# A change to a kernel

A Trainium2 kernel in Tile. Each change is traced through the code before it is run; then its result is given, and at the end why.

## The inputs

From the reference program:

~~~python
D_MODEL = 2048
BATCH = 1
SEQ = 256
DEPTH = 1
D_MIX = D_MODEL
D_SSM = D_MIX // 2
D_ATTN = D_MIX - D_SSM
HEAD_DIM = 64
N_HEADS = D_ATTN // HEAD_DIM
SSM_GROUP = 16
N_SSM_GROUPS = D_SSM // SSM_GROUP
SSM_STATE = 64
DILATIONS = ((128, 1), (512, 4), (2048, 16))
D_FF = ((8 * D_MODEL // 3 + 127) // 128) * 128
DT_MIN = 0.001
DT_MAX = 0.1
EPS = 1e-6
NEG_INF = -1e30
kernel_name = "hymba_s5_longnet_macaron_block"
_first_inputs = setup_inputs
_narrow_inputs = setup_inputs
~~~

The reference program's inputs, by name, type and shape:

~~~text
x: float32 [1, 256, 2048]
ffn1_norm: float32 [1, 2048]
ffn1_w_gate: float32 [1, 2048, 5504]
ffn1_w_up: float32 [1, 2048, 5504]
ffn1_w_down: float32 [1, 5504, 2048]
mix_norm: float32 [1, 2048]
w_in: float32 [1, 2048, 4096]
ssm_log_dt: float32 [1, 64]
ssm_a_re: float32 [1, 64, 64]
ssm_a_im: float32 [1, 64, 64]
ssm_b_re: float32 [1, 64, 64, 16]
ssm_b_im: float32 [1, 64, 64, 16]
ssm_c_re: float32 [1, 64, 16, 64]
ssm_c_im: float32 [1, 64, 16, 64]
ssm_d: float32 [1, 64, 16]
ssm_w_glu: float32 [1, 1024, 1024]
ssm_b_glu: float32 [1, 1024]
ssm_out_norm: float32 [1, 1024]
attn_out_norm: float32 [1, 1024]
w_out: float32 [1, 2048, 2048]
ffn2_norm: float32 [1, 2048]
ffn2_w_gate: float32 [1, 2048, 5504]
ffn2_w_up: float32 [1, 2048, 5504]
ffn2_w_down: float32 [1, 5504, 2048]
final_norm: float32 [2048]
~~~

## The kernel

This version passes the check below.

~~~python
import math
from collections import deque
from contextlib import ExitStack
from functools import partial
import concourse.bass as bass
import concourse.tile as tile
from concourse import mybir
F32 = mybir.dt.float32
F32R = mybir.dt.float32r
AF = mybir.ActivationFunctionType
ALU = mybir.AluOpType
PSUM = bass.MemoryType.PSUM
DRAM = bass.MemoryType.DRAM
P = 128
D_MODEL = 2048
SEQ = 256
D_FF = 5504
D_SSM = 1024
D_ATTN = 1024
EPS = 1e-6
NTB = 2
FCH = [(i * 512, min(512, D_FF - i * 512)) for i in range((D_FF + 511) // 512)]
NSLOT = 32
GROUP = ((0, 2), (3, 1))
class Layer:
    def __init__(self, ctx, tc, ins, out):
        self.tc, self.nc, self.t, self.out = tc, tc.nc, ins, out
        pool = lambda name, bufs, **kw: ctx.enter_context(tc.tile_pool(name=name, bufs=bufs, **kw))
        self.const = pool("const", 1)
        self.wpool = pool("weights", 2)
        self.slots = pool("slots", NSLOT)
        self.work = pool("work", 2)
        self.psum = pool("psum", 1, space=PSUM)
        self.dram = pool("scratch", 1, space=DRAM)
        self.n = 0
        self.later = deque()
        self.soon = deque()
        self.fetch = None
    def name(self, s):
        self.n += 1
        return f"{s}_{self.n}"
    def slot(self, shape, dt=F32, s="sl"):
        return self.slots.tile(shape, dt, tag="slot", name=self.name(s))
    def acc(self, s="acc"):
        return self.psum.tile([P, 512], F32, tag="acc", bufs=4, name=self.name(s))
    def trp(self, s="tr"):
        return self.psum.tile([P, 512], F32, tag="tr", bufs=4, name=self.name(s))
    def tmp(self, shape, tag, bufs, dt=F32):
        return self.work.tile(shape, dt, tag=tag, bufs=bufs, name=self.name(tag))
    def wraw(self, w, r0, nk, c0, n, step=4):
        raw = self.wpool.tile([P, 4, 512], F32, tag="wraw", bufs=3, name=self.name("wraw"))
        for k in range(0, nk, step):
            m = min(step, nk - k)
            self.nc.sync.dma_start(
                raw[:, k : k + m, :n],
                w[r0 + k * P : r0 + (k + m) * P, c0 : c0 + n].rearrange("(k p) n -> p k n", p=P),
            )
        return raw
    def halves(self, raw):
        nc = self.nc
        _, nk, n = raw.shape
        hi = self.wpool.tile([P, 2, 512], F32R, tag="whi", bufs=4, name=self.name("whi"))
        lo = self.wpool.tile([P, 2, 512], F32R, tag="wlo", bufs=4, name=self.name("wlo"))
        nc.scalar.activation(hi[:, :nk, :n], raw, AF.Copy)
        nc.vector.tensor_sub(lo[:, :nk, :n], raw, hi[:, :nk, :n].bitcast(F32))
        return hi, lo
    def mm3(self, out, xh, xl, wh, wl, first, last):
        nc = self.nc
        nc.tensor.matmul(out, xh, wh, start=first, stop=False)
        nc.tensor.matmul(out, xh, wl, start=False, stop=False)
        nc.tensor.matmul(out, xl, wh, start=False, stop=last)
    def product(self, accs, xT, w, r0, nkt, c0, n):
        for k0 in range(0, nkt, 4):
            nk = min(4, nkt - k0)
            raw = self.wraw(w, r0 + k0 * P, nk, c0, n, 2 if self.fetch is not None and k0 == 0 else 4)
            if self.fetch is not None:
                self.fetch(k0 // 4 + 1)
            xh, xl = xT[k0 // 4]
            for kk in range(0, nk, 2):
                n2 = min(2, nk - kk)
                wh, wl = self.halves(raw[:, kk : kk + n2, :n])
                for k in range(n2):
                    for tb in range(NTB):
                        ts = slice(tb * P, (tb + 1) * P)
                        self.mm3(
                            accs[tb][:, :n], xh[:, kk + k, ts], xl[:, kk + k, ts], wh[:, k, :n], wl[:, k, :n],
                            k0 + kk + k == 0, k0 + kk + k == nkt - 1,
                        )
                while self.soon and k0 + kk >= 2:
                    self.soon.popleft()()
                self.step()
    def pair(self):
        return self.slot([P, 4, SEQ], F32R, "xh"), self.slot([P, 4, SEQ], F32R, "xl")
    def transpose_split(self, pair, src, tb, nt, gain=None):
        nc = self.nc
        hi, lo = pair
        ps = self.trp()
        for k in range(nt):
            nc.tensor.transpose(ps[:, k * P : (k + 1) * P], src[:, k * P : (k + 1) * P], self.ident)
        ts = slice(tb * P, (tb + 1) * P)
        if gain is None:
            psv = ps[:, : nt * P].rearrange("p (k t) -> p k t", t=P)
            nc.scalar.activation(hi[:, :nt, ts], psv, AF.Copy)
            nc.vector.tensor_sub(lo[:, :nt, ts], psv, hi[:, :nt, ts].bitcast(F32))
        else:
            for k in range(nt):
                pk = ps[:, k * P : (k + 1) * P]
                nc.scalar.activation(hi[:, k, ts], pk, AF.Copy, scale=gain[:, k : k + 1])
                nc.vector.scalar_tensor_tensor(
                    lo[:, k, ts], pk, gain[:, k : k + 1], hi[:, k, ts].bitcast(F32),
                    op0=ALU.mult, op1=ALU.subtract,
                )
    def stat(self, nchunk):
        return [
            self.tmp([P, nchunk], "stat", 6) for _ in range(NTB)
        ]
    def square(self, stat, c, src, n):
        junk = self.tmp([P, 512], "junk", 1, mybir.dt.bfloat16)
        self.nc.scalar.activation(junk[:, :n], src, AF.Square, accum_out=stat[:, c : c + 1])
    def rstd(self, stat, nchunk, dim):
        nc = self.nc
        r = self.tmp([P, 1], "rstd", 6)
        nc.vector.tensor_reduce(r, stat[:, :nchunk], axis=mybir.AxisListType.X, op=ALU.add)
        nc.vector.tensor_scalar(r, r, 1.0 / dim, EPS, op0=ALU.mult, op1=ALU.add)
        nc.gpsimd.tensor_tensor(r, r, self.mhalf, op=ALU.pow)
        return r
    def gain_rows(self, g, n):
        row = self.slot([16, P], s="gainrow")[:n]
        self.nc.scalar.dma_start(row, g.rearrange("o (k p) -> (o k) p", p=P))
        return row
    def gain_columns(self, row):
        nc = self.nc
        n = row.shape[0]
        ps = self.trp()
        nc.tensor.transpose(ps[:, :n], row, self.ident[:n, :n])
        col = self.const.tile([P, n], F32, name=self.name("gain"))
        nc.vector.tensor_copy(col, ps[:, :n])
        return col
    def step(self):
        while self.later:
            try:
                next(self.later[0])
                return
            except StopIteration:
                self.later.popleft()
    def finish_later(self):
        while self.later:
            self.step()
    def setup(self):
        nc, t = self.nc, self.t
        self.h = self.const.tile([P, NTB, D_MODEL], F32, name="h")
        self.ident = self.const.tile([P, P], F32, name="ident")
        nc.scalar.dma_start(self.ident, t["mask"][:, 3 * P : 4 * P])
        self.even = self.const.tile([P, 3], F32, name="even")
        nc.gpsimd.dma_start(self.even, t["mask"][:, 4 * P :])
        self.mhalf = self.even[:, 2:3]
        self.g_ffn1 = self.const.tile([P, 16], F32, name="g_ffn1")
        nc.scalar.dma_start(self.g_ffn1, t["ffn1_norm"].rearrange("o (k p) -> p (o k)", p=P))
        self.xT = [None] * 4
        self.st = self.stat(4)
        def fetch(c):
            if c > 3 or self.xT[c] is not None:
                return
            cs = slice(c * 512, (c + 1) * 512)
            for tb in range(NTB):
                nc.sync.dma_start(
                    self.h[:, tb, cs], t["x"][0, tb * P : (tb + 1) * P, cs].rearrange("(a j) d -> j a d", j=4)
                )
            self.finish_chunk(c, self.g_ffn1)
        self.r = None
        fetch(0)
        self.fetch = fetch
    def finish_chunk(self, c, gain):
        self.xT[c] = pair = self.pair()
        hs = [self.h[:, tb, c * 512 : (c + 1) * 512] for tb in range(NTB)]
        def transposes():
            for tb in range(NTB):
                self.transpose_split(pair, hs[tb], tb, 4, gain[:, 4 * c : 4 * c + 4])
        if self.r is None:
            transposes()
        else:
            self.soon.append(transposes)
        def squares():
            for tb in range(NTB):
                self.square(self.st[tb], c, hs[tb], 512)
        if self.r is None:
            self.soon.append(squares)
        else:
            squares()
    def norms(self):
        self.r = [self.rstd(self.st[tb], 4, D_MODEL) for tb in range(NTB)]
    def ffn(self, wg, wu, wd, finish):
        nc = self.nc
        gT = []
        for ci, (c0, n) in enumerate(FCH):
            G = [self.acc("g") for _ in range(NTB)]
            self.product(G, self.xT, wg, 0, 16, c0, n)
            U = [self.acc("u") for _ in range(NTB)]
            self.product(U, self.xT, wu, 0, 16, c0, n)
            if self.fetch is not None:
                self.fetch = None
                self.norms()
            pair = self.pair()
            gT.append(pair)
            for tb in range(NTB):
                s = self.tmp([P, 512], "silu", 2)
                nc.scalar.activation(s[:, :n], G[tb][:, :n], AF.Silu, scale=self.r[tb])
                nc.vector.scalar_tensor_tensor(
                    s[:, :n], U[tb][:, :n], self.r[tb], s[:, :n], op0=ALU.mult, op1=ALU.mult
                )
                self.soon.append(partial(self.transpose_split, pair, s, tb, n // P))
        self.xT = [None] * 4
        self.st = self.stat(4)
        for c in range(4):
            Y = [self.acc("y") for _ in range(NTB)]
            self.product(Y, gT, wd, 0, D_FF // P, c * 512, 512)
            for tb in range(NTB):
                hs = self.h[:, tb, c * 512 : (c + 1) * 512]
                nc.vector.scalar_tensor_tensor(hs, Y[tb], 0.5, hs, op0=ALU.mult, op1=ALU.add)
            finish(c)
    def ffn1(self):
        t = self.t
        self.later.append(self.prepare())
        self.ffn(t["ffn1_w_gate"][0], t["ffn1_w_up"][0], t["ffn1_w_down"][0],
                 lambda c: self.finish_chunk(c, self.g_mix))
        self.norms()
    def cmul(self, *args):
        for _ in self.cmuls(*args):
            pass
    def cmuls(self, ore, oim, ar, ai, br, bi, t, every=1):
        v = self.nc.vector
        ops = [
            partial(v.tensor_mul, t[0], ar, br), partial(v.tensor_mul, t[1], ai, bi),
            partial(v.tensor_sub, ore, t[0], t[1]),
            partial(v.tensor_mul, t[2], ar, bi), partial(v.tensor_mul, t[3], ai, br),
            partial(v.tensor_add, oim, t[2], t[3]),
        ]
        for i, op in enumerate(ops):
            op()
            if i % every == every - 1:
                yield
    def horner(self, out, x, coef):
        v = self.nc.vector
        v.tensor_scalar(out, x, coef[-1], None, op0=ALU.mult)
        for c in reversed(coef[:-1]):
            v.scalar_tensor_tensor(out, out, c, x, op0=ALU.add, op1=ALU.mult)
    def round_to_int(self, out, x, scale):
        v = self.nc.vector
        magic = 12582912.0
        v.tensor_scalar(out, x, scale, magic, op0=ALU.mult, op1=ALU.add)
        v.tensor_scalar(out, out, -magic, None, op0=ALU.add)
    def exp(self, out, x, k, r, ki):
        v = self.nc.vector
        v.tensor_scalar(r, x, -87.0, 88.0, op0=ALU.max, op1=ALU.min)
        self.round_to_int(k, r, 1.4426950408889634)
        v.scalar_tensor_tensor(r, k, -0.693359375, r, op0=ALU.mult, op1=ALU.add)
        v.scalar_tensor_tensor(r, k, 2.12194440054690583e-4, r, op0=ALU.mult, op1=ALU.add)
        self.horner(out, r, [1.0 / math.factorial(i) for i in range(1, 9)])
        yield
        v.tensor_scalar(k, k, 127.0, 8388608.0, op0=ALU.add, op1=ALU.mult)
        v.tensor_copy(ki, k)
        v.scalar_tensor_tensor(out, out, 1.0, ki.bitcast(F32), op0=ALU.add, op1=ALU.mult)
    def ssm_powers(self):
        nc, t, v = self.nc, self.t, self.nc.vector
        NB = 32
        rows = self.slot([NB, 3, P], s="arow")
        ld = self.slot([NB, 2], s="ldt")
        for x in range(2):
            for f in range(2):
                k = GROUP[x][f]
                for i, nm in enumerate(("ssm_a_re", "ssm_a_im")):
                    nc.gpsimd.dma_start(rows[x::2, i, f * 64 : f * 64 + 64],
                                        t[nm][0].rearrange("(b k) p -> k b p", k=4)[k])
                nc.gpsimd.dma_start(ld[x::2, f : f + 1], t["ssm_log_dt"][0].rearrange("(b k o) -> k b o", k=4, o=1)[k])
        v.tensor_copy(
            rows[:, 2, :].rearrange("b (g p) -> b g p", g=2), ld.unsqueeze(2).to_broadcast([NB, 2, 64])
        )
        yield
        ps = self.trp()
        for i in range(3):
            nc.tensor.transpose(ps[:, i * NB : (i + 1) * NB], rows[:, i, :], self.ident[:NB, :NB])
        w = self.slot([P, 27, NB], s="par")
        wi = self.slot([P, NB], mybir.dt.int32, s="pari")
        v.tensor_copy(w[:, 0:3, :], ps[:, : 3 * NB].rearrange("p (i b) -> p i b", b=NB))
        W = [w[:, i, :] for i in range(27)]
        lr, li, ldt, dt, mag, th, k, x, x2, sn, cs = W[:11]
        T = W[11:15]
        yield from self.exp(dt, ldt, k, x, wi)
        yield
        v.tensor_mul(x2, lr, dt)
        yield from self.exp(mag, x2, k, x, wi)
        yield
        v.tensor_mul(th, li, dt)
        self.round_to_int(k, th, 1.0 / (2.0 * math.pi))
        c1, c2 = 6.28125, 0.0019350051879882812
        c3 = 2.0 * math.pi - c1 - c2
        for c in (c1, c2, c3):
            v.scalar_tensor_tensor(th, k, -c, th, op0=ALU.mult, op1=ALU.add)
        v.tensor_scalar(x, th, 0.5, None, op0=ALU.mult)
        v.tensor_mul(x2, x, x)
        yield
        self.horner(sn, x2, [(-1.0) ** i / math.factorial(2 * i + 1) for i in range(1, 7)])
        v.scalar_tensor_tensor(sn, sn, 1.0, x, op0=ALU.add, op1=ALU.mult)
        yield
        self.horner(cs, x2, [(-1.0) ** i / math.factorial(2 * i) for i in range(1, 8)])
        v.tensor_scalar(cs, cs, 1.0, None, op0=ALU.add)
        er, ei = W[15], W[16]
        v.scalar_tensor_tensor(ei, sn, 2.0, cs, op0=ALU.mult, op1=ALU.mult)
        v.tensor_mul(er, sn, sn)
        v.tensor_scalar(er, er, -2.0, 1.0, op0=ALU.mult, op1=ALU.add)
        yield
        pw = self.slot([P, 2, 9, NB], s="pow")
        self.pw = pw
        L = [(pw[:, 0, i, :], pw[:, 1, i, :]) for i in range(5)]
        v.memset(L[0][0], 1.0)
        v.memset(L[0][1], 0.0)
        v.tensor_mul(L[1][0], mag, er)
        v.tensor_mul(L[1][1], mag, ei)
        self.cmul(*L[2], *L[1], *L[1], T)
        self.cmul(*L[3], *L[2], *L[1], T)
        self.cmul(*L[4], *L[2], *L[2], T)
        yield
        for i in range(4):
            nc.scalar.activation(pw[:, :, 5 + i], pw[:, :, 3 - i], AF.Copy)
        yield
        nr, den, fr, fi = W[17:21]
        v.tensor_scalar(nr, L[1][0], -1.0, None, op0=ALU.add)
        v.tensor_mul(T[0], lr, lr)
        v.tensor_mul(T[1], li, li)
        v.tensor_add(den, T[0], T[1])
        v.reciprocal(den, den)
        v.tensor_mul(T[0], nr, lr)
        v.tensor_mul(T[1], L[1][1], li)
        v.tensor_add(fr, T[0], T[1])
        v.tensor_mul(fr, fr, den)
        v.tensor_mul(T[0], L[1][1], lr)
        v.tensor_mul(T[1], nr, li)
        v.tensor_sub(fi, T[0], T[1])
        v.tensor_mul(fi, fi, den)
        yield
        b = self.slot([P, 2, NB, 16], s="b")
        bb = self.slot([P, 2, NB, 16], s="bb")
        self.bb = bb
        for i, nm in enumerate(("ssm_b_re", "ssm_b_im")):
            for x in range(2):
                for f in range(2):
                    nc.gpsimd.dma_start(b[f * 64 : f * 64 + 64, i, x::2],
                                        t[nm][0].rearrange("(b k) p h -> k p b h", k=4)[GROUP[x][f]])
        tt = [self.slot([P, 2, NB, 16], s="tb") for _ in range(2)]
        bc = lambda a: a.unsqueeze(2).to_broadcast([P, NB, 16])
        yield from self.cmuls(bb[:, 0], bb[:, 1], bc(fr), bc(fi), b[:, 0], b[:, 1],
                              [tt[0][:, 0], tt[0][:, 1], tt[1][:, 0], tt[1][:, 1]])
        v.tensor_mul(mag, mag, mag)
        v.tensor_mul(mag, mag, mag)
        for i, src in ((23, er), (24, ei), (25, mag)):
            nc.scalar.activation(W[i][:64], src[:64], AF.Copy)
            for x in range(2):
                nc.scalar.activation(W[i][64:, x::2], src[64:, 1 - x :: 2], AF.Copy)
        er, ei, mag = W[23:26]
        for ct in range(8):
            dec = self.slot([P, 4, 64], s="dec")
            nc.gpsimd.memset(dec[:, :, 0:1], 0.0)
            nc.scalar.activation(
                dec[:, :, 1:], mag[:, 4 * ct : 4 * ct + 4].unsqueeze(2).to_broadcast([P, 4, 63]), AF.Copy
            )
            nc.gpsimd.dma_start(self.sE[ct][:, 2], dec)
        yield
        E = [[self.slot([P, 16, 64], s="E") for _ in range(2)] for _ in range(2)]
        et = [self.slot([P, 2, 16, 32], s="et") for _ in range(2)]
        def squared(e, o):
            v.tensor_mul(T[0], e[1], e[1])
            v.tensor_scalar(o[0], T[0], -2.0, 1.0, op0=ALU.mult, op1=ALU.add)
            v.scalar_tensor_tensor(o[1], e[1], 2.0, e[0], op0=ALU.mult, op1=ALU.mult)
        def unit(e):
            v.tensor_mul(T[0], e[0], e[0])
            v.tensor_mul(T[1], e[1], e[1])
            v.tensor_add(T[0], T[0], T[1])
            v.tensor_scalar(T[0], T[0], -0.5, 1.5, op0=ALU.mult, op1=ALU.add)
            v.tensor_mul(e[0], e[0], T[0])
            v.tensor_mul(e[1], e[1], T[0])
        e, o = (er, ei), (W[21], W[22])
        for _ in range(2):
            squared(e, o)
            e, o = o, e
            unit(e)
        yield
        for hf in range(2):
            v.memset(E[0][hf][:, :, 0:1], 1.0)
            v.memset(E[1][hf][:, :, 0:1], 0.0)
        m = 1
        while m < 64:
            for hf in range(2):
                bs = slice(16 * hf, 16 * hf + 16)
                bc = lambda a: a[:, bs].unsqueeze(2).to_broadcast([P, 16, m])
                Er, Ei = E[0][hf], E[1][hf]
                tm = [et[0][:, 0, :, :m], et[0][:, 1, :, :m], et[1][:, 0, :, :m], et[1][:, 1, :, :m]]
                turn = self.cmuls(Er[:, :, m : 2 * m], Ei[:, :, m : 2 * m], Er[:, :, :m], Ei[:, :, :m],
                                  bc(e[0]), bc(e[1]), tm, max(1, min(6, 16 // m)))
                yield from turn
            if m < 32:
                squared(e, o)
                e, o = o, e
                unit(e)
            m *= 2
        for ct in range(8):
            for i in range(2):
                nc.gpsimd.dma_start(self.sE[ct][:, i], E[i][ct // 4][:, 4 * (ct % 4) : 4 * (ct % 4) + 4, :])
    def group_load(self, ct):
        cx = self.slot([P, 640], s="cin")
        cin = cx[:, :256].rearrange("q (i d p) -> q i d p", i=2, d=2)
        for i, nm in enumerate(("ssm_c_re", "ssm_c_im")):
            src = self.t[nm][0].rearrange("g h p -> (g h) p")[ct * P : (ct + 1) * P]
            for d in range(2):
                self.nc.gpsimd.dma_start(cin[:, i, d, :], src)
        return cx
    def ssm_groups(self):
        nc, v = self.nc, self.nc.vector
        cx = self.group_load(0)
        for ct in range(8):
            cin = cx[:, :256].rearrange("q (i d p) -> q i d p", i=2, d=2)
            cd = cx[:, 256:512].rearrange("s (i r x f h) -> s i r x f h", i=2, r=2, x=2, f=2)
            cc = cx[:, 512:640].rearrange("s (i b h) -> s i b h", i=2, b=4)
            nc.gpsimd.memset(cx[:, 256:512], 0.0)
            ps = self.trp()
            for i in range(2):
                nc.tensor.transpose(
                    ps[:, i * P : (i + 1) * P], cin[:, i].rearrange("q d p -> q (d p)"), self.ident
                )
            pv = ps[:, : 2 * P].rearrange("s (i r k h) -> s i r k h", i=2, r=2, k=4)
            for i, sign in enumerate((1.0, -1.0)):
                nc.scalar.activation(cd[:64, i, :, :, 0, :], pv[:64, i, :, 0::3, :], AF.Copy, scale=sign)
                for x in range(2):
                    nc.scalar.activation(cd[64:, i, :, x, 1, :], pv[64:, i, :, 2 - x, :], AF.Copy, scale=sign)
            if ct < 7:
                nxt = self.group_load(ct + 1)
            cdv = cx[:, 256:512].rearrange("s (n f h) -> s n f h", f=2, h=16)
            v.tensor_add(cc.rearrange("s i b h -> s (i b) h"), cdv[:, :, 0, :], cdv[:, :, 1, :])
            def powered(mre, mim, k0, signs):
                tt = self.slot([P, 4, 256], s="tt")
                def product(t, power, m):
                    for r in range(2):
                        bs = slice(4 * ct + 2 * r, 4 * ct + 2 * r + 2)
                        v.tensor_mul(
                            tt[:, t, r * P : (r + 1) * P].rearrange("s (j x h) -> s x j h", j=4, x=2),
                            self.pw[:, power, k0 : k0 + 4, bs].rearrange("s k b -> s b k").unsqueeze(3)
                            .to_broadcast([P, 2, 4, 16]),
                            m[:, 2 * r : 2 * r + 2].unsqueeze(2).to_broadcast([P, 2, 4, 16]),
                        )
                product(0, 0, mre)
                product(1, 1, mim)
                v.tensor_tensor(tt[:, 0], tt[:, 0], tt[:, 1], op=signs[0])
                yield tt
                product(2, 0, mim)
                product(3, 1, mre)
                v.tensor_tensor(tt[:, 2], tt[:, 2], tt[:, 3], op=signs[1])
                yield tt
            bs = slice(4 * ct, 4 * ct + 4)
            for tb in powered(self.bb[:, 0, bs], self.bb[:, 1, bs], 5, (ALU.subtract, ALU.add)):
                yield
            C4 = self.slot([P, 2, 4, P], s="C4")
            nc.gpsimd.memset(C4.rearrange("s i b x -> s (i b x)"), 0.0)
            for tc in powered(cc[:, 0], cc[:, 1], 1, (ALU.add, ALU.subtract)):
                yield
            c4 = C4.rearrange("s i (r w) (j x h) -> s i r w j x h", w=2, x=2, h=16)
            for i in range(2):
                ti = tc[:, 2 * i].rearrange("s (r j x h) -> s r j x h", r=2, j=4, x=2)
                for f in range(2):
                    fs = slice(64 * f, 64 * f + 64)
                    for w in range(2):
                        x = w ^ f
                        nc.scalar.activation(c4[fs, i, :, w, :, x, :], ti[fs, :, :, x, :], AF.Copy)
            nc.gpsimd.dma_start(self.sC[ct], C4)
            BT = self.slot([P, 2, 4, P], s="BT")
            ps = self.trp()
            for i in range(2):
                for r in range(2):
                    o = (2 * i + r) * P
                    nc.tensor.transpose(ps[:, o : o + P], tb[:, 2 * i, r * P : (r + 1) * P], self.ident)
            bv = BT.rearrange("q i (r w) (f p) -> q (i r) w f p", w=2, f=2)
            pv = ps.rearrange("q (n f p) -> q n f p", f=2, p=64)
            for w in range(2):
                for f in range(2):
                    x = w ^ f
                    nc.scalar.activation(bv[:, :, w, f, :], pv[:, :, f, :], AF.Copy, scale=self.even[:, x : x + 1])
            nc.gpsimd.dma_start(self.sB[ct], BT)
            ps = self.trp()
            for r in range(2):
                for i in range(2):
                    nc.tensor.matmul(
                        ps[:, r * 64 : (r + 1) * 64], tb[:, 2 * i, r * P : (r + 1) * P],
                        cx[:, 256 + i * P + r * 64 : 256 + i * P + r * 64 + 64], start=i == 0, stop=i == 1,
                    )
            v.tensor_copy(self.H[:, 2 * ct : 2 * ct + 2], ps[:, :P].rearrange("q (r c) -> q r c", r=2))
            cx = nxt
    def ssm_direct(self):
        nc, t, v = self.nc, self.t, self.nc.vector
        q = slice(96, 128)
        d = self.slot([P, 16, 2], s="d")
        for x in range(2):
            for f in range(2):
                nc.gpsimd.dma_start(
                    d[96 + 16 * x : 112 + 16 * x, :, f : f + 1],
                    t["ssm_d"].rearrange("o (b k) h -> k h b o", k=4)[GROUP[x][f]],
                )
        yield
        dm = self.slot([P, 16, 64], s="dm")
        Hv = self.H.rearrange("q b (x f h) -> q b x f h", x=2, f=2)
        dv = dm.rearrange("q b (x f h) -> q b x f h", x=2, f=2)
        eye = self.ident[q, q].rearrange("q (x h) -> q x h", x=2).unsqueeze(1).to_broadcast([32, 16, 2, 16])
        for f in range(2):
            v.tensor_mul(dv[q, :, :, f, :], eye,
                         d[q, :, f : f + 1].unsqueeze(3).to_broadcast([32, 16, 2, 16]))
        v.tensor_add(self.H[q], self.H[q], dm[q])
        yield
        for i in range(4):
            for j in range(i, 4):
                for x in range(2):
                    p0 = (3 - (j - i)) * 32 + x * 16
                    r0, c0 = i * 32 + x * 16, j * 32 + x * 16
                    for w in range(2):
                        nc.gpsimd.dma_start(self.sH[r0 : r0 + 16, w::2, c0 : c0 + 16], Hv[p0 : p0 + 16, :, x, w ^ x, :])
    def prepare(self):
        nc, t = self.nc, self.t
        for _ in range(6):
            yield
        self.mask = self.const.tile([P, 3 * P], F32, name="mask")
        nc.gpsimd.dma_start(self.mask, t["mask"][:, : 3 * P])
        rows = [self.gain_rows(t[g], n) for g, n in
                (("mix_norm", 16), ("ffn2_norm", 16), ("ssm_out_norm", 8), ("attn_out_norm", 8))]
        d = lambda shape, s: self.dram.tile(shape, F32, name=s)
        self.sB = [d([P, 2, 4, P], f"sB{c}") for c in range(8)]
        self.sC = [d([P, 2, 4, P], f"sC{c}") for c in range(8)]
        self.sE = [d([P, 3, 4, 64], f"sE{c}") for c in range(8)]
        self.sH = d([P, 32, P], "sH")
        for _ in range(4):
            yield
        self.g_mix, self.g_ffn2, self.g_ssm, self.g_att = (self.gain_columns(r) for r in rows)
        self.H = self.slot([P, 16, 64], s="H")
        yield from self.ssm_powers()
        yield from self.ssm_groups()
        z = self.slot([P, 8, P], s="zero")
        nc.gpsimd.memset(z, 0.0)
        for i in range(4):
            nc.gpsimd.dma_start(self.sH[:, 8 * i : 8 * i + 8, :], z)
        yield from self.ssm_direct()
    def scan_load(self, ct):
        nc = self.nc
        B = self.slot([P, 2, 4, P], s="B")
        nc.gpsimd.dma_start(B, self.sB[ct])
        E = self.slot([P, 3, 256], s="Em")
        nc.gpsimd.dma_start(E, self.sE[ct].rearrange("s i b a -> s i (b a)"))
        C = self.slot([P, 2, 4, P], s="C")
        nc.gpsimd.dma_start(C, self.sC[ct])
        H = self.slot([P, 4, P], s="Hm")
        nc.gpsimd.dma_start(H, self.sH[:, 4 * ct : 4 * ct + 4, :])
        return B, E, C, H
    def ssm_scans(self, u4, y4, ahead):
        nc, v = self.nc, self.nc.vector
        def inputs(ct, B):
            u = u4[ct // 4][:, 4 * (ct % 4) : 4 * (ct % 4) + 4]
            bu = self.trp("bu")
            for i in range(2):
                for b in range(4):
                    o = i * 256 + b * 64
                    nc.tensor.matmul(bu[:, o : o + 64], B[:, i, b], u[:, b], start=True, stop=True)
            return u, bu
        def outputs(ct, u, C, H, S):
            yp = self.trp("yp")
            for b in range(4):
                o = slice(b * 64, b * 64 + 64)
                nc.tensor.matmul(yp[:, o], H[:, b], u[:, b], start=True, stop=False)
                nc.tensor.matmul(yp[:, o], C[:, 0, b], S[:, 0, b], start=False, stop=False)
                nc.tensor.matmul(yp[:, o], C[:, 1, b], S[:, 1, b], start=False, stop=True)
            nc.scalar.activation(y4[ct // 4][:, 4 * (ct % 4) : 4 * (ct % 4) + 4],
                                 yp[:, :256].rearrange("x (b a) -> x b a", b=4), AF.Gelu_apprx_tanh)
        two = lambda a: a.rearrange("s (r x) -> s r x", r=2)
        u, bu = inputs(0, ahead[0][0])
        yield
        for ct in range(8):
            B, E, C, H = ahead.pop(0)
            if ct + 2 < 8:
                ahead.append(self.scan_load(ct + 2))
            m = self.slot([P, 2, 512], s="m")
            z = self.slot([P, 2, 512], s="z")
            S = self.slot([P, 2, 4, 64], s="S")
            nc.gpsimd.memset(S[:, :, :, 0:1], 0.0)
            for i in range(2):
                v.tensor_mul(two(m[:, i]), two(bu), E[:, i].unsqueeze(1).to_broadcast([P, 2, 256]))
            yield
            zr, zi = z[:, 0, 0:256], z[:, 0, 256:512]
            v.tensor_add(zr, m[:, 0, 0:256], m[:, 1, 256:512])
            v.tensor_sub(zi, m[:, 0, 256:512], m[:, 1, 0:256])
            sr, si = z[:, 1, 0:256], z[:, 1, 256:512]
            v.tensor_tensor_scan(sr, E[:, 2], zr, 0.0, op0=ALU.mult, op1=ALU.add)
            v.tensor_tensor_scan(si, E[:, 2], zi, 0.0, op0=ALU.mult, op1=ALU.add)
            if ct % 4:
                outputs(*late)
            if ct < 7:
                nxt = inputs(ct + 1, ahead[0][0])
            yield
            for i in range(2):
                v.tensor_mul(two(m[:, i]), two(z[:, 1]), E[:, i].unsqueeze(1).to_broadcast([P, 2, 256]))
            yield
            mv = m.rearrange("s i (r b a) -> s i r b a", r=2, b=4)[:, :, :, :, 0:63]
            v.tensor_sub(S[:, 0, :, 1:], mv[:, 0, 0], mv[:, 1, 1])
            v.tensor_add(S[:, 1, :, 1:], mv[:, 0, 1], mv[:, 1, 0])
            late = (ct, u, C, H, S)
            u, bu = nxt
            yield
            if ct % 4 == 3:
                outputs(*late)
                yield
    def project(self, c0):
        accs = [self.acc("pr") for _ in range(NTB)]
        self.product(accs, self.xT, self.t["w_in"][0], 0, 16, c0, 512)
        return accs
    def project_rows(self, c0, s):
        accs = self.project(c0)
        out = []
        for tb in range(NTB):
            o = self.tmp([P, 512], "silu", 2)
            self.nc.scalar.activation(o, accs[tb], AF.Copy, scale=self.r[tb])
            out.append(o)
        return out
    def project_heads(self, c0):
        rows = self.project_rows(c0, "qk")
        T = self.slot([P, 4, SEQ], s="qkT")
        def transposes():
            for tb in range(NTB):
                ps = self.trp()
                for k in range(4):
                    self.nc.tensor.transpose(ps[:, k * P : (k + 1) * P], rows[tb][:, k * P : (k + 1) * P], self.ident)
                self.nc.vector.tensor_copy(
                    T[:, :, tb * P : (tb + 1) * P], ps.rearrange("p (k t) -> p k t", t=P)
                )
        self.soon.append(transposes)
        return T
    def attend(self, qT, kT, v, ao):
        nc, dv = self.nc, self.nc.vector
        def scores(tb, q4, g, st):
            if g == 0:
                st["mx"] = self.tmp([P, 2, 2], "mx", 3)
                st["den"] = self.tmp([P, 2, 2], "den", 3)
            mx, den = st["mx"], st["den"]
            nk = (tb + 1) * P
            mask = self.mask[:, 0:P] if tb == 0 else self.mask[:, P : 3 * P]
            S = self.trp("s")
            pt = self.slot([P, 2, 512], s="pt")
            hs = slice(64 * g, 64 * g + 64)
            for i in range(2):
                hp = 2 * q4 + i
                nc.tensor.matmul(S[:, i * nk : (i + 1) * nk], qT[hs, hp, tb * P : (tb + 1) * P],
                                 kT[hs, hp, :nk], start=True, stop=True)
            for i in range(2):
                cs = slice(i * nk, (i + 1) * nk)
                dv.tensor_tensor_reduce(
                    out=pt[:, 0, cs], in0=S[:, cs], in1=mask, scale=1.0, scalar=-3.0e38,
                    op0=ALU.add, op1=ALU.max, accum_out=mx[:, g, i : i + 1],
                )
            dv.tensor_scalar(mx[:, g], mx[:, g], -0.125, None, op0=ALU.mult)
            for i in range(2):
                cs = slice(i * nk, (i + 1) * nk)
                nc.scalar.activation(pt[:, 0, cs], pt[:, 0, cs], AF.Exp, scale=0.125,
                                     bias=mx[:, g, i : i + 1], accum_out=den[:, g, i : i + 1])
            return pt
        def turned(pt, tb):
            n = 2 * (tb + 1) * P
            ps = self.trp()
            for k in range(n // P):
                nc.tensor.transpose(ps[:, k * P : (k + 1) * P], pt[:, 0, k * P : (k + 1) * P], self.ident)
            nc.scalar.activation(pt[:, 1, :n], ps[:, :n], AF.Copy)
        def values(pt, tb, q4, g, st):
            if g == 0:
                st["o"] = self.trp("o")
            O, den = st["o"], st["den"]
            Ov = O[:, :256].rearrange("p (g i e) -> p g i e", g=2, i=2)
            for i in range(2):
                h = 2 * (2 * q4 + i) + g
                for kb in range(tb + 1):
                    k = i * (tb + 1) + kb
                    nc.tensor.matmul(Ov[:, g, i], pt[:, 1, k * P : (k + 1) * P],
                                     v[kb][:, h * 64 : (h + 1) * 64], start=kb == 0, stop=kb == tb)
            if g == 1:
                dv.reciprocal(den, den)
                dv.tensor_mul(
                    ao[tb][:, q4 * 256 : (q4 + 1) * 256].rearrange("p (i g e) -> p g i e", g=2, e=64),
                    Ov, den.unsqueeze(3).to_broadcast([P, 2, 2, 64]),
                )
        groups = []
        for tb in range(NTB):
            for q4 in range(2):
                st = {}
                groups += [(tb, q4, g, st) for g in range(2)]
        pts = []
        for i in range(len(groups) + 2):
            if i >= 2:
                values(pts[i - 2], *groups[i - 2])
            if 1 <= i <= len(groups):
                turned(pts[i - 1], groups[i - 1][0])
            if i < len(groups):
                pts.append(scores(*groups[i]))
            yield
    def mixer(self):
        nc, t, dv = self.nc, self.t, self.nc.vector
        u4 = []
        ahead = [self.scan_load(0), self.scan_load(1)]
        for c in range(2):
            rows = self.project_rows(3 * D_ATTN + c * 512, "u")
            x = self.slot([P, 16, 64], s="u4")
            for tb in range(NTB):
                dv.transpose(x[:, :, tb * 32 : tb * 32 + 32], rows[tb].rearrange("p (b c) -> p b c", c=32))
            u4.append(x)
        y4 = [self.slot([P, 16, 64], s="y4") for _ in range(2)]
        y = [self.slot([P, D_SSM], s="y") for _ in range(NTB)]
        def scans():
            yield from self.ssm_scans(u4, y4, ahead)
            for c in range(2):
                for tb in range(NTB):
                    dv.transpose(y[tb][:, c * 512 : (c + 1) * 512].rearrange("p (b c) -> p b c", c=32),
                                 y4[c][:, :, tb * 32 : tb * 32 + 32])
                yield
            for c in range(2):
                for tb in range(NTB):
                    self.transpose_split(yT[c], y[tb][:, c * 512 : (c + 1) * 512], tb, 4)
                yield
        def attention(c):
            yield from self.attend(*qkv[c], ao[c])
            aT.append(self.pair())
            for tb in range(NTB):
                self.square(st_att[tb], c, ao[c][tb], 512)
            yield
            for tb in range(NTB):
                self.transpose_split(aT[c], ao[c][tb], tb, 4, self.g_att[:, 4 * c : 4 * c + 4])
                yield
        def values(c):
            accs = self.project(2 * D_ATTN + c * 512)
            v = []
            for tb in range(NTB):
                x = self.slot([P, 512], s="v")
                nc.scalar.activation(x, accs[tb], AF.Copy, scale=self.r[tb])
                v.append(x)
            return v
        st_att, aT = self.stat(2), []
        bg = self.slot([P, D_SSM], s="bglu")
        nc.gpsimd.dma_start(bg, t["ssm_b_glu"].broadcast_to([P, D_SSM]))
        ao = [[self.slot([P, 512], s="ao") for _ in range(NTB)] for _ in range(2)]
        yT = [self.pair() for _ in range(2)]
        self.later.append(scans())
        qkv = [[self.project_heads(0), self.project_heads(D_ATTN), values(0)]]
        qkv.append([self.project_heads(512), self.project_heads(D_ATTN + 512)])
        self.finish_later()
        self.later.append(attention(0))
        st = self.stat(2)
        sT = []
        for c in range(2):
            cs = slice(c * 512, (c + 1) * 512)
            accs = [self.acc("gl") for _ in range(NTB)]
            self.product(accs, yT, t["ssm_w_glu"][0], 0, 8, c * 512, 512)
            sT.append(self.pair())
            for tb in range(NTB):
                s = self.tmp([P, 512], "silu", 2)
                dv.tensor_add(s, accs[tb], bg[:, cs])
                nc.scalar.activation(s, s, AF.Sigmoid)
                dv.tensor_mul(s, s, y[tb][:, cs])
                self.square(st[tb], c, s, 512)
                self.soon.append(partial(
                    self.transpose_split, sT[c], s, tb, 4, self.g_ssm[:, 4 * c : 4 * c + 4]))
        r_ssm = [self.rstd(st[tb], 2, D_SSM) for tb in range(NTB)]
        qkv[1].append(values(1))
        self.later.append(attention(1))
        self.xT = [None] * 4
        self.st = self.stat(4)
        for half in range(2):
            if half:
                self.finish_later()
                r_att = [self.rstd(st_att[tb], 2, D_ATTN) for tb in range(NTB)]
            for c in range(4):
                accs = [self.acc("wo") for _ in range(NTB)]
                self.product(accs, aT if half else sT, t["w_out"][0], half * 1024, 8, c * 512, 512)
                r = r_att if half else r_ssm
                for tb in range(NTB):
                    hs = self.h[:, tb, c * 512 : (c + 1) * 512]
                    dv.scalar_tensor_tensor(hs, accs[tb], r[tb], hs, op0=ALU.mult, op1=ALU.add)
                if half:
                    self.finish_chunk(c, self.g_ffn2)
        self.norms()
    def ffn2(self):
        t, nc = self.t, self.nc
        self.gfin = None
        self.ffn(t["ffn2_w_gate"][0], t["ffn2_w_up"][0], t["ffn2_w_down"][0], self.last_chunk)
        out = self.out
        for tb in range(NTB):
            r = self.tmp([P, 1], "rstd", 6)
            nc.vector.tensor_scalar(r, self.st[tb][:, 3:4], 1.0 / D_MODEL, self.part[tb], op0=ALU.mult, op1=ALU.add)
            nc.gpsimd.tensor_tensor(r, r, self.mhalf, op=ALU.pow)
            for c in (3, 0, 1, 2):
                cs = slice(c * 512, (c + 1) * 512)
                hs = self.h[:, tb, cs]
                if c == 3:
                    nc.vector.scalar_tensor_tensor(hs, hs, r, self.gfin[c], op0=ALU.mult, op1=ALU.mult)
                elif c == 1:
                    nc.vector.tensor_scalar(hs, hs, r, None, op0=ALU.mult)
                else:
                    nc.scalar.activation(hs, hs, AF.Copy, scale=r)
                nc.sync.dma_start(out[0, tb * P : (tb + 1) * P, cs].rearrange("(a j) d -> j a d", j=4), hs)
    def last_chunk(self, c):
        nc = self.nc
        if self.gfin is None:
            gf = self.t["final_norm"].rearrange("(o d) -> o d", o=1)
            self.gfin = [self.slot([P, 512], s="gfin") for _ in range(4)]
            for i in range(4):
                nc.scalar.dma_start(
                    self.gfin[i], gf[:, i * 512 : (i + 1) * 512].broadcast_to([P, 512])
                )
        for tb in range(NTB):
            hs = self.h[:, tb, c * 512 : (c + 1) * 512]
            self.square(self.st[tb], c, hs, 512)
            if c < 3:
                nc.vector.tensor_mul(hs, hs, self.gfin[c])
        if c == 2:
            self.part = []
            for tb in range(NTB):
                p = self.tmp([P, 1], "rstd", 6)
                nc.vector.tensor_reduce(p, self.st[tb][:, :3], axis=mybir.AxisListType.X, op=ALU.add)
                nc.vector.tensor_scalar(p, p, 1.0 / D_MODEL, EPS, op0=ALU.mult, op1=ALU.add)
                self.part.append(p)
    def build(self):
        self.setup()
        self.ffn1()
        self.mixer()
        self.ffn2()
_INS = ['x', 'ffn1_norm', 'ffn1_w_gate', 'ffn1_w_up', 'ffn1_w_down', 'mix_norm', 'w_in',
        'ssm_log_dt', 'ssm_a_re', 'ssm_a_im', 'ssm_b_re', 'ssm_b_im', 'ssm_c_re', 'ssm_c_im', 'ssm_d',
        'ssm_w_glu', 'ssm_b_glu', 'ssm_out_norm', 'attn_out_norm', 'w_out',
        'ffn2_norm', 'ffn2_w_gate', 'ffn2_w_up', 'ffn2_w_down', 'final_norm']
def branch_mask():
    import numpy as np
    q = np.arange(SEQ)
    tok = (q // P) * P + 4 * (q % 32) + (q % P) // 32
    dist = tok[:, None] - tok[None, :]
    count = ((dist >= 0) & (dist <= 128)).astype(np.int64)
    for d in (4, 16):
        count = count + ((dist >= 0) & (dist % d == 0))
    m = np.where(count > 0, 8.0 * np.log(np.maximum(count, 1)), -1.0e30).astype(np.float32)
    odd = (np.arange(P) // 16) % 2
    even = np.stack([1 - odd, odd, np.full(P, -0.5)], axis=1).astype(np.float32)
    return np.ascontiguousarray(
        np.concatenate([m[:P, :P], m[P:, :], np.eye(P, dtype=np.float32), even], axis=1))
def kernel(**inputs):
    import numpy as np
    import concourse.bacc as bacc
    from concourse.bass_utils import run_bass_kernel_spmd
    nc = bacc.Bacc("TRN2", target_bir_lowering=False, num_devices=1)
    arrays, aps = {}, {}
    for name in _INS:
        a = np.ascontiguousarray(inputs[name])
        arrays[f"in_{name}"] = a
        aps[name] = nc.dram_tensor(f"in_{name}", a.shape, mybir.dt.from_np(a.dtype), kind="ExternalInput").ap()
    arrays["mask"] = branch_mask()
    aps["mask"] = nc.dram_tensor("mask", (P, 4 * P + 3), F32, kind="ExternalInput").ap()
    out = nc.dram_tensor("out_0", (1, SEQ, D_MODEL), F32, kind="ExternalOutput").ap()
    with tile.TileContext(nc) as tc:
        with ExitStack() as ctx:
            Layer(ctx, tc, aps, out).build()
    r = run_bass_kernel_spmd(nc, [arrays], core_ids=[0])
    return r.results[0]["out_0"]
~~~

## The check

Each version is built for the chip and then run in the instruction-level simulator with its race detector on. The run must end, and the outputs must be finite and agree with the reference within bounds. A version can fail by a data race, a semaphore race, a deadlock, NaN or inf, wrong values, a read of memory that it has not written, or a refusal by the build. The simulator fills memory that was never written with NaN and refuses most reads of bytes that still belong to an earlier tile. Tile gives a tile its slot at its first write; tiles of one tag take their slots in the order in which the code first writes them, while other ready work may be reordered; a deadlock over slots is found when the kernel is built.

## Change 1, to the kernel above

~~~diff
--- before.py
+++ after.py
@@ -156,6 +156,11 @@
         self.mhalf = self.even[:, 2:3]
         self.g_ffn1 = self.const.tile([P, 16], F32, name="g_ffn1")
         nc.scalar.dma_start(self.g_ffn1, t["ffn1_norm"].rearrange("o (k p) -> p (o k)", p=P))
+        warm = self.slot([P, 512], F32R, s="warm")
+        nc.vector.memset(warm, 0.0)
+        idle = self.acc("idle")
+        for _ in range(8):
+            nc.tensor.matmul(idle, warm[:, :P], warm, start=True, stop=True)
         self.xT = [None] * 4
         self.st = self.stat(4)
         def fetch(c):
@@ -275,7 +280,8 @@
         v.tensor_copy(
             rows[:, 2, :].rearrange("b (g p) -> b g p", g=2), ld.unsqueeze(2).to_broadcast([NB, 2, 64])
         )
-        yield
+        for _ in range(5):
+            yield
         ps = self.trp()
         for i in range(3):
             nc.tensor.transpose(ps[:, i * NB : (i + 1) * NB], rows[:, i, :], self.ident[:NB, :NB])
~~~

### Trace

1. Diff inventory.
   - Hunk 1, `setup`: adds `warm`, [P, 512] F32R, tag "slot" (32 bufs); a VectorE memset; `idle`, one bank of PSUM tag "acc" (4 bufs); eight matmuls into it.
   - Hunk 2, `ssm_powers`: one `yield` becomes five, between the `rows[:, 2, :]` copy and the first `ps = self.trp()`. Touches the pacing of `prepare`, and so tags "slot" and "tr".

2. Who writes `warm` before its read? `nc.vector.memset(warm, 0.0)` covers all 512 columns on 128 partitions. The matmuls read `warm[:, :P]` and `warm`, inside those bytes. Tile adds the VectorE to TensorE wait. No unwritten byte is read.

3. Matmul shapes: stationary [128,128], moving [128,512], output [128,512] F32, which is 2048 bytes, exactly one bank. Both operands are F32R, the same dtype `mm3` uses. Each matmul has `start=True, stop=True`, so each clears and overwrites its own bank. The eight writes sit on one engine, and the Trainium skill's PSUM page says matmul writes land in issue order. Nothing reads `idle`, so zeros go nowhere.

4. Is the memset legal with an F32R output? VectorE already writes F32R outputs in `nc.vector.tensor_sub(lo...)`, but every other memset in the kernel targets F32. Zero is exactly representable after any rounding, so the value is safe. The Trainium skill does not say whether memset takes float32r. This is an open build risk, not closed by a line.

5. Tag "acc": order of first writes is idle, g, g, u, u. With four buffers, the second `u` needs a bank. `idle` is released after the eighth matmul, which precedes all of them on TensorE and waits only for the memset. No cycle. Stale `has_written` bits in that bank are cleared by the group's `first` matmul.

6. Tag "slot": `warm` takes 2048 bytes of a slot already sized at 4096 by `[P, 4, SEQ]`. It is released after the eighth matmul, before the xT pairs need more than 8 of 32 slots. No SBUF growth.

7. Does `prepare` still end before `mixer` reads its scratch? `ffn1` has no `finish_later`, and `scan_load(0)` reads sB, sE, sC and sH. Yields: 6+4 = 10 in `prepare`. In `ssm_powers`: 5 (was 1), 4 for the two exps, 6 through `fi`, 6 in the `bb` cmuls, 1 after `dec`, 1 after `unit`. The doubling loop gives m=1:1, m=2:1, m=4:1, m=8:3, m=16:6, m=32:6, or 18 per half and 36 in all. That is 59, was 55. `ssm_groups`: 4 x 8 = 32. `ssm_direct`: 2. Total 103, so 104 calls finish it.

8. Steps available: each gate or up product has 8, so 11 chunks give 176. Each down product has 43 k-tiles: 20 steps plus 2, or 22, and four give 88. Total 264. `prepare` ends at call 104, in chunk 6, well before the first down product reads `self.g_mix` through `finish_chunk`. The `g_mix` assignment itself comes before the changed line.

9. Does the delay squeeze slots into a deadlock? xT holds 8. A gT pair is first written in the second iteration of the following product, so chunk n has 2n gT slots. The E phase spans about calls 33 to 69, ending in chunk 4: 8+8 = 16, plus H, par, pow, bb, four E and two et = 10, giving 26. The last group runs in chunk 6: 8+12 = 20, plus H, pow, bb, up to two cin, two tt, C4 and BT = 9, giving 29. `ssm_direct` adds z, d, dm and H: 24. All are below 32. Early on, at the end of chunk 1, xT 8 and gT 2 join par, pow, bb, the eight dec and H, about 22.

10. Values held across the extra yields: `rows` and `ld` stay live in their slots. The `trp` tile is taken after the yields and evacuated by `v.tensor_copy(w[:, 0:3, :], ...)` in the same segment, so no "tr" bank is held across them. All four "tr" banks keep turning.

11. Race check: `warm`'s slot reuse waits for its readers, and the identity load is untouched. Scratch writes still precede `scan_load` in trace order.

12. Weighing: the extra yields leave 160 spare steps and at least three free slots, and the warm-up result is unread. The riskiest new access is the TensorE read of `warm`, closed for content by the full-tile memset. The residual doubt is a build refusal of an F32R memset, which no printed line settles. The forecast is a pass with that reservation.

Verdict before the run: it passes the check (chance of passing: 57 in 100).

### Result

The version was refused by the build.

~~~text
AssertionError: memset: ap has dtype dt.float32r, which MEMSET cannot write (the compiler back end fails NEFF generation with NCC_IXCG864, an ISA check); memset a float32 bitcast of the access pattern instead, ap.bitcast(dt.float32), which fills it with the constant's float32 bits (a float32r matmul truncates the low 12 mantissa bits of whatever the tile holds)
  line 870, in kernel: Layer(ctx, tc, aps, out).build()
  line 834, in build: self.setup()
  line 160, in setup: nc.vector.memset(warm, 0.0)
~~~

## Trying a fix

Step 4 of the trace left this open. The message names `dt.float32r` as a dtype that MEMSET cannot write, at line 160, `nc.vector.memset(warm, 0.0)`, where `warm` is F32R. The repair has to fill the same bytes through a float32 bitcast while the matmuls keep reading F32R.

~~~diff
--- before.py
+++ after.py
@@ -158,5 +158,5 @@
         nc.scalar.dma_start(self.g_ffn1, t["ffn1_norm"].rearrange("o (k p) -> p (o k)", p=P))
         warm = self.slot([P, 512], F32R, s="warm")
-        nc.vector.memset(warm, 0.0)
+        nc.vector.memset(warm.bitcast(F32), 0.0)
         idle = self.acc("idle")
         for _ in range(8):
~~~

The bitcast gives MEMSET a float32 output over the same 512 columns, and zero has the same bits in both dtypes, so the matmuls read written zeros. `bitcast` is used elsewhere on slices of tiles, here on a whole tile, a small risk. A check that float32r operands come from a rounding producer could still object. The yields stay within the steps and slots counted by steps 7 to 9, so a pass is likely. Chance of passing: 77 in 100.

The patched version passed the check.

The run confirms that MEMSET through a float32 bitcast is accepted and that the F32R matmuls may read its bytes; the patched version was not run on a chip. The patch cures the fault and gives up nothing. "here on a whole tile" is not new: `exp` calls `ki.bitcast(F32)` on the whole tile `wi`. The added yields were run only together with the warm-up.

## Why change 1 failed

The deciding rule comes from the build message: MEMSET cannot write a float32r output, whatever the constant. The passing kernel kept clear of it because its memsets are all on F32 tiles, while the F32R outputs in `halves` and `transpose_split` come from `activation`, `tensor_sub` and `scalar_tensor_tensor`.

On a chip. The build refuses this version, so no program exists and nothing reaches a chip.

The trace in hindsight. Step 4 is where the forecast turned. It noted that every other memset targets F32 and left the refusal open, and the last step still forecast a pass. Legality by dtype belongs to the instruction. The `tensor_sub` that step 4 cited writes F32R legally, yet says nothing of MEMSET, and zero being representable is a point about values, not about what the instruction may write. The printed code held the warning: no memset had an F32R output, and `.bitcast(F32)` was in use wherever VectorE reads F32R data. The patched version uses that same form for the write.

The counts of steps 7 and 8 hold on a recount: 59, 103, call 104 and 264. Step 9 is slightly off. It counts `H` among the slots of the E phase, but `self.H` is first written in `ssm_groups`, so on its own list the total there is 25, not 26. Its count of about 22 for the end of chunk 1 includes `H` too early in the same way. Step 10 is also wrong to keep `ld` live across the added yields: its last reader is the `rows[:, 2, :]` copy before them, and only `rows` is read afterwards. Nothing in the verdict depended on these slips.

To carry over. When a change adds a memset on a float32r tile, check the output dtype against what MEMSET itself can write, and do not infer legality from a different instruction that writes float32r or from the constant being zero.
